# A change to a kernel

A Trainium2 kernel in Tile. Each change is traced through the code before it is run; then its result is given, and at the end why.

## The inputs

From the reference program:

~~~python
D_MODEL = 2048
BATCH = 1
SEQ = 256
DEPTH = 1
CHUNK = 64
HEAD_DIM = 64
D_SSD = D_MODEL
D_RWKV = D_MODEL
D_MIX = D_SSD + D_RWKV
SSD_HEADS = D_SSD // HEAD_DIM
SSD_GROUPS = 4
SSD_HPG = SSD_HEADS // SSD_GROUPS
SSD_STATE = 128
CONV_WIDTH = 4
D_XBC = D_SSD + 2 * SSD_GROUPS * SSD_STATE
RWKV_HEADS = D_RWKV // HEAD_DIM
DECAY_LORA = 96
AAA_LORA = 96
GATE_LORA = 256
D_RWKV_IN = 3 * D_RWKV + DECAY_LORA + AAA_LORA + GATE_LORA
D_IN = D_SSD + D_XBC + SSD_HEADS + D_RWKV_IN
D_FF = -(-8 * D_MODEL // (3 * 256)) * 256
RMS_EPS = 1e-6
GATED_NORM_EPS = 1e-5
GN_EPS = 64e-5
kernel_name = "hymba_style_ssd_rwkv7_hybrid_block"
_first_inputs = setup_inputs
_narrow_inputs = setup_inputs
~~~

The reference program's inputs, by name, type and shape:

~~~text
x: float32 [1, 256, 2048]
norm1_g: float32 [1, 2048]
w_in: float32 [1, 2048, 11744]
ssd_conv_w: float32 [1, 4, 3072]
ssd_conv_b: float32 [1, 3072]
ssd_dt_bias: float32 [1, 32]
ssd_A_log: float32 [1, 32]
ssd_D: float32 [1, 32]
ssd_norm_g: float32 [1, 2048]
rwkv_mu: float32 [1, 6592]
rwkv_w0: float32 [1, 2048]
rwkv_w2: float32 [1, 96, 2048]
rwkv_a0: float32 [1, 2048]
rwkv_a2: float32 [1, 96, 2048]
rwkv_g2: float32 [1, 256, 2048]
rwkv_k_k: float32 [1, 2048]
rwkv_k_a: float32 [1, 2048]
rwkv_r_k: float32 [1, 2048]
rwkv_gn_w: float32 [1, 2048]
rwkv_gn_b: float32 [1, 2048]
w_out: float32 [1, 4096, 2048]
norm2_g: float32 [1, 2048]
w_gate: float32 [1, 2048, 5632]
w_up: float32 [1, 2048, 5632]
w_down: float32 [1, 5632, 2048]
norm_f_g: float32 [2048]
~~~

## The kernel

This version passes the check below. Parts that the changes do not touch are left out, as marked.

~~~python
import heapq
from collections import deque
from contextlib import ExitStack
import concourse.bass as bass
import concourse.tile as tile
from concourse import mybir
from concourse.masks import make_identity
from concourse._compat import with_exitstack
F32 = mybir.dt.float32
F32R = mybir.dt.float32r
AF = mybir.ActivationFunctionType
ALU = mybir.AluOpType
AX = mybir.AxisListType
P = 128
T = 256
# ... lines 16 to 27 left out
class Side:
# ... lines 29 to 32 left out
    def at(self, tick, fn):
        heapq.heappush(self.q, (self.clock + tick, self.n, fn))
# ... lines 35 to 38 left out
    def tick(self):
        self.clock += 1
        while self.q and self.q[0][0] <= self.clock:
            heapq.heappop(self.q)[2]()
# ... lines 43 to 46 left out
def tile_hybrid_block(ctx: ExitStack, tc: tile.TileContext, x, norm1_g, w_in, conv_w, conv_b, dt_bias, A_log, D_skip,
                      ssd_norm_g, mu, w0, w2, a0, a2, g2, k_k, k_a, r_k, gn_w, gn_b, w_out, norm2_g, w_gate, w_up,
                      w_down, norm_f_g, out):
    nc = tc.nc
    PS = bass.MemoryType.PSUM
    x = x[0]
    out = out[0]
    w_in, conv_w, w2, a2, g2 = w_in[0], conv_w[0], w2[0], a2[0], g2[0]
    w_out, w_gate, w_up, w_down = w_out[0], w_gate[0], w_up[0], w_down[0]
    const = ctx.enter_context(tc.tile_pool(name="const", bufs=1))
    big = ctx.enter_context(tc.tile_pool(name="big", bufs=1))
    wpool = ctx.enter_context(tc.tile_pool(name="wpool", bufs=3))
    mm = ctx.enter_context(tc.tile_pool(name="mm", bufs=4, space=PS))
    mx = ctx.enter_context(tc.tile_pool(name="mx", bufs=4, space=PS))
    dram = ctx.enter_context(tc.tile_pool(name="dram", bufs=2, space=bass.MemoryType.DRAM))
    side = Side()
    def mmt(name):
        return mm.tile([P, 2, T], F32, name=name, tag="mm")
    def mxt(name):
        return mx.tile([P, 512], F32, name=name, tag="mx")
    def bc(ap, n):
        return ap.unsqueeze(ap.ndim).broadcast_to(list(ap.shape) + [n])
    h = big.tile([P, 2, D], F32, name="h")
    xv = x.rearrange("(b p) d -> p b d", p=P)
    ident = const.tile([P, P], F32, name="ident")
    make_identity(nc, ident)
    def constcol(val, name):
        t = const.tile([P, 1], F32, name=name)
        nc.vector.memset(t, val)
        return t
# ... lines 77 to 82 stand in the diff
    init = init_st.enter_context(tc.tile_pool(name="init", bufs=1))
    rown = init.tile([16, P], F32, name="rown")
    nc.sync.dma_start(out=rown, in_=norm1_g[0].rearrange("(r c) -> r c", c=P))
    for b in range(2):
        for n in range(2):
            nc.sync.dma_start(out=h[:, b, n * 1024:(n + 1) * 1024], in_=xv[:, b, n * 1024:(n + 1) * 1024])
    rows = [init.tile([P, P], F32, name=f"rows{i}") for i in range(3)]
    def load_rows(i, r0, vec, n):
        nc.gpsimd.dma_start(out=rows[i][r0:r0 + n], in_=vec.rearrange("(r c) -> r c", c=P))
    nc.vector.memset(rows[1], 0.0)
    nc.vector.memset(rows[2], 0.0)
    N2, NS, CB, GD, WD, AD = 0, 16, 32, 56, 58, 59
    load_rows(1, N2, norm2_g[0], 16)
    load_rows(1, NS, ssd_norm_g[0], 16)
    load_rows(1, CB, conv_b[0], 24)
    load_rows(1, GD, mu[0, 6336:6592], 2)
    nc.gpsimd.dma_start(out=rows[1][WD:WD + 1, 0:96], in_=mu[0:1, 6144:6240])
    nc.gpsimd.dma_start(out=rows[1][AD:AD + 1, 0:96], in_=mu[0:1, 6240:6336])
    MU, W0, A0, KK, KA, RK = 0, 48, 64, 80, 96, 112
    load_rows(0, MU, mu[0, 0:6144], 48)
    for r0, v in ((W0, w0), (A0, a0), (KK, k_k), (KA, k_a), (RK, r_k)):
        load_rows(0, r0, v[0], 16)
    for j in range(4):
        load_rows(2, 24 * j, conv_w[j], 24)
    colN = const.tile([P, 16], F32, name="colN")
    ps = mxt("ps_cols")
    nc.tensor.transpose(out=ps[:, :16], in_=rown, identity=ident[:16, :16])
    nc.vector.tensor_copy(colN, ps[:, :16])
    colA = const.tile([P, P], F32, name="colA")
    colB = const.tile([P, P], F32, name="colB")
    colC = const.tile([P, P], F32, name="colC")
    def split(raw):
        hi = wpool.tile(list(raw.shape), F32R, name="whi", tag="whi", bufs=4)
        lo = wpool.tile(list(raw.shape), F32R, name="wlo", tag="wlo", bufs=4)
        nc.scalar.copy(hi, raw)
        nc.vector.tensor_tensor(lo, raw, hi.bitcast(F32), ALU.subtract)
        return hi, lo
    uh = ul = None
    ssq = [const.tile([P, 2, 4], F32, name=f"ssq{i}") for i in range(3)]
    rstd = [const.tile([P, 2], F32, name=f"rstd{i}") for i in range(3)]
    def square(i, pool, b, n, eng):
        src = h[:, b, n * 512:(n + 1) * 512]
        acc = ssq[i][:, b, n:n + 1]
        if eng == "act":
            nc.scalar.activation(pool.tile([P, 512], F32, name="sq_a"), src, AF.Square, accum_out=acc)
        else:
            nc.vector.scalar_tensor_tensor(pool.tile([P, 512], F32, name="sq_v"), src, 1.0, src, ALU.mult, ALU.mult,
                                           accum_out=acc)
    def finish(i, b):
        r = rstd[i][:, b:b + 1]
        nc.vector.tensor_reduce(r, ssq[i][:, b], axis=AX.X, op=ALU.add)
        nc.scalar.activation(r, r, AF.Sqrt, bias=eps6, scale=1.0 / D)
        nc.vector.reciprocal(r, r)
        return r
    def to_channels(i, gcol, pool):
        nonlocal uh, ul
        uh = big.tile([P, KT, T], F32R, name="uh")
        ul = big.tile([P, KT, T], F32R, name="ul")
        for n in range(4):
            xn = []
            for b in range(2):
                t = pool.tile([P, 512], F32, name="n_x", bufs=4)
                nc.vector.tensor_scalar(t, h[:, b, n * 512:(n + 1) * 512], rstd[i][:, b:b + 1], None, ALU.mult)
                xn.append(t)
            for k2 in range(2):
                ps = mxt("ps_n").rearrange("p (a t) -> p a t", a=2)
# ... lines 149 to 152 left out
                for j in range(2):
                    k = 4 * n + 2 * k2 + j
                    g = gcol[:, k:k + 1]
                    nc.scalar.activation(uh[:, k], ps[:, j], AF.Copy, scale=g)
                    nc.vector.scalar_tensor_tensor(ul[:, k], ps[:, j], g, uh[:, k].bitcast(F32), ALU.mult,
                                                   ALU.subtract)
    def load_a(w, cols, k0):
        raw = wpool.tile([P, 4, 256], F32, name="raw", tag="raw", bufs=4)
        wv = w.rearrange("(k p) c -> p k c", p=P)
        for at, n, c in cols:
            nc.sync.dma_start(out=raw[:, :, at:at + n], in_=wv[:, k0:k0 + 4, c:c + n])
        return raw
    def gemm_a(w, cols, name):
        ps = mmt(name)
        for k0 in range(0, KT, 4):
# ... lines 168 to 177 left out
            side.tick()
        return ps
    def gemm_b(w, r0, c0, acts, name):
        ps = [mmt(name).rearrange("p a t -> p (a t)") for _ in range(2)]
        n = len(acts)
        wv = w[r0:r0 + n * P, c0:c0 + 512].rearrange("(k p) c -> p k c", p=P)
        for k0 in range(0, n, 2):
            raw = wpool.tile([P, 2, 512], F32, name="raw", tag="raw", bufs=4)
            nc.sync.dma_start(out=raw, in_=wv[:, k0:k0 + 2])
            hi, lo = split(raw)
            for k in range(2):
                kt = k0 + k
                first, last = kt == 0, kt == n - 1
                ah, al = acts[kt]
                for b in range(2):
                    s = slice(b * P, (b + 1) * P)
                    nc.tensor.matmul(ps[b], ah[:, s], hi[:, k], start=first, stop=False)
                    nc.tensor.matmul(ps[b], ah[:, s], lo[:, k], start=False, stop=False)
                    nc.tensor.matmul(ps[b], al[:, s], hi[:, k], start=False, stop=last)
            side.tick()
        return ps
    def add_out(w, r0, ys, then=None):
        acts = [(yh[:, k], yl[:, k]) for yh, yl in ys for k in range(2)]
        for n in range(4):
            ps = gemm_b(w, r0, n * 512, acts, "ps_o")
            for b in range(2):
                d = h[:, b, n * 512:(n + 1) * 512]
                nc.vector.tensor_tensor(d, ps[b], d, ALU.add)
                if then is not None:
                    then(b, n)
    for b in range(2):
        for n in range(4):
            square(0, init, b, n, ("act", "vec")[n % 2])
        finish(0, b)
    to_channels(0, colN, init)
    for r, c in ((rows[1], colB), (rows[0], colA), (rows[2], colC)):
        ps = mxt("ps_cols")
        nc.tensor.transpose(out=ps[:, :P], in_=r, identity=ident)
        nc.vector.tensor_copy(c, ps[:, :P])
    init_st.close()
    trimask = const.tile([P, P], F32, name="trimask")
    nc.gpsimd.memset(trimask, 1.0)
    nc.gpsimd.affine_select(out=trimask, in_=trimask, compare_op=ALU.is_ge, fill=0.0, base=0, pattern=[[1, P]],
                            channel_multiplier=-1)
    mask2 = const.tile([P, 2, 64], F32, name="mask2")
    nc.gpsimd.memset(mask2, 1.0)
    for hh in range(2):
        for s in range(2):
            m = mask2[hh * 64:(hh + 1) * 64, s]
            nc.gpsimd.affine_select(out=m, in_=m, compare_op=ALU.is_gt if s == 0 else ALU.is_ge, fill=0.0,
                                    base=0, pattern=[[1, 64]], channel_multiplier=-1)
    sel = const.tile([P, 2, P], F32, name="sel")
    nc.vector.memset(sel, 0.0)
    for s in range(2):
        for hh in range(2):
            a = hh * 64
            nc.vector.tensor_tensor(sel[:, s, a + 32 * s:a + 32 * s + 32], ident[:, a:a + 32], ident[:, a + 32:a + 64],
                                    ALU.add)
    bmask = const.tile([P, 4], F32, name="bmask")
    nc.vector.tensor_reduce(bmask, ident[:, 0:64].rearrange("p (b t) -> p b t", t=16), axis=AX.X, op=ALU.add)
    bm2 = const.tile([P, 4], F32, name="bm2")
    nc.vector.tensor_reduce(bm2, ident[:, 64:128].rearrange("p (b t) -> p b t", t=16), axis=AX.X, op=ALU.add)
    nc.vector.tensor_tensor(bmask, bmask, bm2, ALU.add)
    pmask = const.tile([P, 2], F32, name="pmask")
    nc.vector.tensor_tensor(pmask, bmask[:, 0:2], bmask[:, 2:4], ALU.add)
    hmask = const.tile([P, 2], F32, name="hmask")
    nc.vector.tensor_tensor(hmask, bmask[:, 0:4:2], bmask[:, 1:4:2], ALU.add)
    msk16 = const.tile([P, 32], F32, name="msk16")
    nc.vector.memset(msk16, 0.0)
    nc.vector.tensor_copy(msk16[:, 0:16], pmask[:, 1:2].broadcast_to([P, 16]))
    smask = const.tile([P, 8, 64], mybir.dt.bfloat16, name="smask")
    nc.vector.memset(smask, 1.0)
    nc.vector.memset(smask[:, :, 0:1], 0.0)
    omA = const.tile([P, 48], F32, name="omA")
    nc.vector.tensor_scalar(omA, colA[:, MU:MU + 48], -1.0, 1.0, ALU.mult, ALU.add)
    omB = const.tile([P, 4], F32, name="omB")
    nc.vector.tensor_scalar(omB, colB[:, GD:GD + 4], -1.0, 1.0, ALU.mult, ALU.add)
    hwa = const.tile([P, 48], F32, name="hwa")
    nc.vector.tensor_scalar(hwa[:, 0:32], colA[:, W0:W0 + 32], 0.5, None, ALU.mult)
    nc.vector.tensor_scalar(hwa[:, 32:48], colA[:, KA:KA + 16], 0.5, None, ALU.mult)
    oka = const.tile([P, 16], F32, name="oka")
    nc.vector.tensor_scalar(oka, hwa[:, 32:48], -1.0, 1.0, ALU.mult, ALU.add)
    lora = ctx.enter_context(tc.tile_pool(name="lora", bufs=1))
    wd_t = lora.tile([96, T], F32, name="wd_t")
    ad_t = lora.tile([96, T], F32, name="ad_t")
    gd_t = lora.tile([P, 2, T], F32, name="gd_t")
    dt_c = lora.tile([P, T], F32, name="dt_c")
    def shift(dst, ps, om, m, n=P):
        nc.scalar.activation(dst, ps, AF.Copy, scale=om)
        nc.vector.scalar_tensor_tensor(dst[:, 1:], ps[:, :T - 1], m, dst[:, 1:], ALU.mult, ALU.add)
    ps = gemm_a(w_in, [(0, 96, CWD), (96, 32, CDT), (128, 128, CAD)], "ps_l0")
# ... lines 269 to 272 left out
    ps = gemm_a(w_in, [(0, 256, CGD)], "ps_l1")
    for j in range(2):
        shift(gd_t[:, j], ps[:, j], omB[:, j:j + 1], colB[:, GD + j:GD + j + 1])
    nc.scalar.activation(gd_t, gd_t, AF.Tanh, scale=0.5)
    nc.vector.tensor_scalar(gd_t, gd_t, 0.5, 0.5, ALU.mult, ALU.add)
    ssdc = ctx.enter_context(tc.tile_pool(name="ssdc", bufs=1))
# ... lines 279 to 283 left out
    cs_d = dram.tile([32, T], F32, name="cs_d", bufs=1)
    def dt_steps():
# ... lines 286 to 288 left out
        def s1():
            ps = mxt("ps_dt")
            for b in range(2):
                nc.tensor.transpose(out=ps[:, b * P:(b + 1) * P], in_=dt_c[:, b * P:(b + 1) * P], identity=ident)
            pv = ps[:, :T].rearrange("p (b c) -> p b c", b=2)[:, :, 96:128]
            nc.vector.tensor_tensor(v[0], pv, dtb[:, 0].unsqueeze(1).broadcast_to(mid), ALU.add)
            nc.scalar.activation(nA, dtb[:, 1], AF.Exp)
            nc.vector.scalar_tensor_tensor(v[1], v[0], -1.0, v[0], ALU.mult, ALU.max)
            nc.scalar.activation(v[1], v[1], AF.Exp, scale=-1.0)
            nc.vector.tensor_scalar(v[2], v[1], 2.0, None, ALU.add)
            nc.vector.reciprocal(v[2], v[2])
            nc.vector.tensor_tensor(v[1], v[1], v[2], ALU.mult)
            nc.vector.tensor_tensor(v[2], v[1], v[1], ALU.mult)
        def s2():
            nc.vector.tensor_scalar(v[3], v[2], 1.0 / 17, 1.0 / 15, ALU.mult, ALU.add)
            for c in (13, 11, 9, 7, 5, 3, 1):
                nc.vector.tensor_tensor(v[3], v[3], v[2], ALU.mult)
                nc.vector.tensor_scalar(v[3], v[3], 1.0 / c, None, ALU.add)
            nc.vector.scalar_tensor_tensor(v[3], v[3], 2.0, v[1], ALU.mult, ALU.mult)
            nc.vector.scalar_tensor_tensor(dt, v[0], 0.0, v[3], ALU.max, ALU.add)
            nc.vector.tensor_tensor(v[0], dt, nA.unsqueeze(1).broadcast_to(mid), ALU.mult)
            nc.vector.tensor_scalar(v[0], v[0], -1.0, None, ALU.mult)
        def s3():
            ps = mxt("ps_cs")
            ps2 = mxt("ps_cs2")
# ... lines 314 to 317 left out
            cst = pp.tile([32, T], F32, name="cst", tag="tmp", bufs=1)
            nc.vector.tensor_copy(cst, ps2[:32, :T])
            nc.sync.dma_start(out=cs_d, in_=cst)
        return [s1, s2, s3]
    side.spread(dt_steps(), 0, 4)
    ypool = ctx.enter_context(tc.tile_pool(name="ypool", bufs=2))
    est = ExitStack()
    rp = est.enter_context(tc.tile_pool(name="rp", bufs=1))
    pst = ExitStack()
    pp = pst.enter_context(tc.tile_pool(name="pp", bufs=1, side="right"))
    yq = deque()
    NCH = 8
    def rwkv_pair(pi, st):
        cb0 = 2 * pi
        def tl(name, shape=(P, 2, T), bufs=1, tag=None):
            return rp.tile(list(shape), F32, name=name, tag=tag or name, bufs=bufs)
        def pl(name, shape=(P, 2, T), bufs=1):
            return pp.tile(list(shape), F32, name=name, tag=name, bufs=bufs)
        def col(c, base, j):
            return c[:, base + cb0 + j:base + cb0 + j + 1]
        def ch(t):
            return t.rearrange("p b (c t) -> p (b c) t", c=4)
        def load():
            c0 = cb0 * P
            st["w2"] = pl("w2s", (96, 256))
            st["a2"] = pl("a2s", (96, 256))
            nc.sync.dma_start(out=st["w2"], in_=w2[:, c0:c0 + 256])
            nc.sync.dma_start(out=st["a2"], in_=a2[:, c0:c0 + 256])
        def load2():
            c0 = cb0 * P
            st["g2"] = tl("g2s", (P, 2, 256))
            nc.sync.dma_start(out=st["g2"], in_=g2[:, c0:c0 + 256].rearrange("(k p) c -> p k c", p=P))
            st["gnw"] = tl("gnw", (P, 2, 64))
            st["gnb"] = tl("gnb", (P, 2, 64))
            for t, src in ((st["gnw"], gn_w), (st["gnb"], gn_b)):
                s = src[0, c0:c0 + 256].rearrange("(b h v) -> h b v", h=2, v=64)
                for hh in range(2):
                    nc.sync.dma_start(out=t[hh * 64:(hh + 1) * 64], in_=s[hh].partition_broadcast(64))
        def decay():
            ps = mxt("ps_lw").rearrange("p (b t) -> p b t", b=2)
            th = pl("th")
            for j in range(2):
# ... lines 360 to 366 stand in the diff
            pr = pl("pr", (P, NCH, 65))
            nc.gpsimd.memset(pr[:, :, 0:1], 1.0)
            nc.scalar.activation(pr[:, :, 1:65], ch(cst), AF.Exp, scale=-DECAY)
            pin = pl("pin")
            nc.scalar.activation(pin, cst, AF.Exp, scale=DECAY)
            pt = tl("pt", (P, NCH), 3)
            nc.vector.tensor_copy(pt, pr[:, :, 64])
            st["pr"], st["pin"], st["pt"] = pr, pin, pt
        def rate():
            ps = mxt("ps_la").rearrange("p (b t) -> p b t", b=2)
            ta = pl("ta")
            for j in range(2):
                nc.tensor.matmul(ps[:, j], st["a2"][:, j * P:(j + 1) * P], ad_t, start=True, stop=True)
            for j in range(2):
                nc.scalar.activation(ta[:, j], ps[:, j], AF.Tanh, bias=col(hwa, 16, j), scale=0.5)
            st["ta"] = ta
        def keys():
            k, ta = st["k"], st["ta"]
# ... lines 385 to 392 stand in the diff
            q, kp, ta, pin = (st[n] for n in ("q", "kp", "ta", "pin"))
            nc.vector.scalar_tensor_tensor(ta, ta, 1.0, q, ALU.add, ALU.mult)
            bt = tl("bt")
            nc.vector.tensor_tensor(bt, ta, pin, ALU.mult)
            kt = tl("kt")
            nc.vector.tensor_tensor(kt, kp, pin, ALU.mult)
            st["bt"], st["kt"] = bt, kt
        def keysum():
            red = tl("red", (P, 2, NCH, 2), 2)
            sq = pl("tmp")
            nc.scalar.activation(sq, st["q"], AF.Square)
            headsum(red[:, 0], sq)
            st["red"] = red
        def headsum(dst, src):
            tr = pl("tmp2", (P, NCH, 64))
            nc.vector.transpose(tr.rearrange("p c t -> p (c t)"), src.rearrange("p b t -> p (b t)"))
            nc.vector.tensor_reduce(dst.rearrange("p c s -> p (c s)"),
                                    tr.rearrange("p c (s t) -> p (c s) t", t=32), axis=AX.X, op=ALU.add)
        def recept():
            ar = tl("ar", (P, NCH, 2, 64), 2)
            nc.vector.tensor_tensor(ar[:, :, 0], ch(st["q"]), st["pr"][:, :, 0:64], ALU.mult)
            nc.vector.tensor_tensor(ar[:, :, 1], ch(st["r"]), st["pr"][:, :, 1:65], ALU.mult)
            st["ar"] = ar
        def sums():
            red, r, kp = st["red"], st["r"], st["kp"]
            rk = pl("tmp")
            for j in range(2):
                nc.vector.scalar_tensor_tensor(rk[:, j], r[:, j], col(colA, RK, j), kp[:, j], ALU.mult, ALU.mult)
            headsum(red[:, 1], rk)
            ps = mxt("ps_sum")
# ... lines 423 to 425 left out
            nn = tl("nn", (P, NCH), 3)
            nc.vector.tensor_scalar(nn, po[:, 0], 1e-24, -2.0, ALU.max, ALU.mult)
            nc.vector.reciprocal(nn, nn)
            bon = tl("bon", (P, NCH), 3)
            nc.vector.tensor_copy(bon, po[:, 1])
            st["nn"], st["bon"] = nn, bon
        def hd(t, hh):
            return t[hh * 64:(hh + 1) * 64]
        def swap(dst, src, tmp):
# ... lines 435 to 439 left out
            for hh in range(2):
                for a in range(2):
                    p0, p1 = hh * 64 + 32 * a, hh * 64 + 32 * (1 - a)
                    nc.scalar.copy(dv[p0:p0 + 32, :, 1 - a], tv[p1:p1 + 32, :, a])
        def tok(name, key):
            def f():
                src = st[key]
                st[name] = tl(name, (P, NCH, 64), 2)
                swap(st[name], ch(src), pl("tmp2", (P, NCH, 64)))
            return f
        def amat(name, key, half):
            def f():
                if half == 0:
                    st[name] = tl(name, (P, NCH, 2, 64), 2)
                dst = st[name]
                src = ch(st[key])
                ps = mxt("ps_a").rearrange("p (c t) -> p c t", c=4)
                for c in range(4):
                    for hh in range(2):
                        nc.tensor.matmul(hd(ps, hh)[:, c], hd(src, hh)[:, half * 4 + c],
                                         hd(st["ar"], hh)[:, half * 4 + c].rearrange("p a t -> p (a t)"),
                                         start=True, stop=True)
                nc.vector.tensor_tensor(dst[:, half * 4:half * 4 + 4].rearrange("p c a t -> p c (a t)"), ps,
                                        mask2.rearrange("p a t -> p (a t)").unsqueeze(1).broadcast_to([P, 4, P]),
                                        ALU.mult)
                if name == "atb":
                    d = dst[:, half * 4:half * 4 + 4, 0]
                    nc.vector.tensor_tensor(d, d, bc(st["nn"][:, half * 4:half * 4 + 4], 64), ALU.mult)
            return f
        def inv_out():
            tm = tl("t1", (P, NCH, 4, 16), 2)
            nc.vector.tensor_tensor(tm, st["atb"][:, :, 0].rearrange("p c (b t) -> p c b t", t=16),
                                    bc(bmask, 16).unsqueeze(1).broadcast_to([P, NCH, 4, 16]), ALU.mult)
            dg = tl("dg", (P, NCH, 16))
            nc.vector.tensor_reduce(dg, tm.rearrange("p c b t -> p c t b"), axis=AX.X, op=ALU.add)
            sc = dram.tile([NCH, P, 16], F32, name="sc_n")
# ... lines 476 to 483 left out
        def inv_level(s):
            def f():
                nb, xb = st["nb"], st["xb"]
                nm = 8 // s
                def blocks(t, at, swap):
                    v = t[:, :nm * 34 * s].rearrange("p (m x) -> p m x", m=nm)[:, :, at:at + 16 * s]
# ... lines 490 to 499 left out
                if s == 2:
                    cut = [(slice(0, nm), r) for r in range(s)]
                    shp = [64, nm, s, s]
                    tv = tt[:, :nm * s * s].rearrange("p (r m c) -> p m r c", r=s, c=s)
                else:
                    cut = [(m, slice(0, s)) for m in range(nm)]
                    shp = [64, s, s, s]
                    tv = tt[:, :nm * s * s].rearrange("p (m r c) -> p m r c", r=s, c=s)
                tj = tv.rearrange("p m j c -> p m c j")
                def product(out, a, b):
                    for m, r in cut:
# ... lines 511 to 515 left out
                        nc.vector.tensor_reduce(out[:, m, r], pv, axis=AX.X, op=ALU.add)
# ... lines 517 to 519 left out
        def inv_in():
# ... lines 521 to 523 left out
            for key, src in (("XT", xbt), ("X", xv)):
                sc = dram.tile([NCH, P, 16], F32, name="sc_" + key)
                nc.sync.dma_start(out=sc.rearrange("c (x i) t -> (c x) i t", i=16), in_=src)
                cm = tl("cm", (P, NCH, 16), 2)
                nc.sync.dma_start(out=cm, in_=sc.rearrange("c p t -> p c t"))
                dst = tl(key, (P, NCH, 32))
                shp = [P, NCH, 2, 16]
                nc.vector.tensor_tensor(dst.rearrange("p c (b t) -> p c b t", t=16),
                                        cm.unsqueeze(2).broadcast_to(shp),
                                        bc(pmask, 16).unsqueeze(1).broadcast_to(shp), ALU.mult)
                st[key] = dst
        def blocks32(out, lhs, rhs, rows):
            for c in range(NCH):
# ... lines 537 to 540 left out
        def psb():
            return mxt("ps_b")[:, :NCH * 32].rearrange("p (c t) -> p c t", t=32)
        def lev16a():
            ps = psb()
            at = st["atb"][:, :, 0].rearrange("p c (m t) -> p c m t", m=2)
            for m in range(2):
                blocks32(ps, at[:, :, m], st["X"], [(h0 + 32 * m, h0 + 32 * m) for h0 in (0, 64)])
            t1 = tl("t1s", (P, NCH, 32))
            nc.vector.tensor_tensor(t1, ps, msk16.unsqueeze(1).broadcast_to([P, NCH, 32]), ALU.mult)
            st["t1"] = t1
        def lev16b():
            psx = psb()
            pst_ = psb()
            blocks32(pst_, st["t1"], st["XT"], D4)
            blocks32(psx, st["XT"], st["t1"], D2)
            for h0 in (0, 64):
                xx = st["X"][h0:h0 + 32]
                nc.vector.tensor_tensor(xx, psx[h0:h0 + 32], xx, ALU.add)
            nc.vector.tensor_tensor(st["XT"], pst_, st["XT"], ALU.add)
        def lev32a():
            ps = psb()
            blocks32(ps, st["atb"][:, :, 0, 32:64], st["X"], [(0, 32), (64, 96)])
            t1 = tl("t1s", (P, NCH, 32))
            for h0 in (32, 96):
                nc.scalar.copy(t1[h0:h0 + 32], ps[h0:h0 + 32])
            st["t1"] = t1
            xf = tl("XF", (P, NCH, 2, 32), 2)
            shp = [P, NCH, 2, 32]
            nc.vector.tensor_tensor(xf, st["XT"].unsqueeze(2).broadcast_to(shp),
                                    bc(hmask, 32).unsqueeze(1).broadcast_to(shp), ALU.mult)
            st["XF"] = xf
        def lev32b():
            ps = psb()
            blocks32(ps, st["t1"], st["XT"], [(32, 0), (96, 64)])
            for h0 in (0, 64):
                nc.scalar.copy(st["XF"][h0:h0 + 32, :, 1], ps[h0:h0 + 32])
            st["XF"] = st["XF"].rearrange("p c s t -> p c (s t)")
        def step_r(c):
            def f():
                ps = mxt("ps_r").rearrange("p (b t) -> p b t", b=8)
# ... lines 581 to 594 stand in the diff
                        nc.tensor.matmul(hd(ps, hh)[:, j], hd(st["XF"], hh)[:, 4 * j + c], hd(rs, hh)[:, j],
                                         start=True, stop=True)
                ws = tl("ws", (P, 2, 64), 2)
                nc.vector.tensor_tensor(ws, ps[:, 0:2], bc(st["nn"][:, c::4], 64), ALU.mult)
                st["ws"] = ws
            return f
        def step_s(c):
            def f():
                ws = st["ws"]
                if c < 3:
                    ps = mxt("ps_s").rearrange("p (b t) -> p b t", b=8)
                    for j in range(2):
                        cc = 4 * j + c
                        for hh in range(2):
                            nc.tensor.matmul(hd(ps, hh)[:, j], hd(st["ktt"], hh)[:, cc], hd(st["vt"], hh)[:, cc],
                                             start=True, stop=False)
                        for hh in range(2):
                            nc.tensor.matmul(hd(ps, hh)[:, j], hd(st["btt"], hh)[:, cc], hd(ws, hh)[:, j],
                                             start=False, stop=True)
                    sn = tl("sn", (P, 2, 64), 2)
                    pt = st["pt"][:, c::4]
                    if c:
                        nc.vector.tensor_tensor(sn, ps[:, 0:2], st["S"], ALU.add)
# ... lines 618 to 657 stand in the diff
                nc.vector.tensor_tensor(yj, yj, st["gnb"][:, j].unsqueeze(1).broadcast_to([P, 4, 64]), ALU.add)
            vb = tl("ysq", (P, NCH, 64))
            nc.vector.tensor_tensor(vb, st["vt"], bc(st["bon"], 64), ALU.mult)
            nc.vector.tensor_tensor(Y, Y, vb, ALU.add)
        def final():
            yc = tl("yc", (P, NCH, 64), tag="ysq")
            swap(yc, st["Y"], tl("ysw", (P, NCH, 64), 2, tag="t1"))
            psg = mxt("ps_g").rearrange("p (b t) -> p b t", b=2)
            for j in range(2):
                for kk in range(2):
                    nc.tensor.matmul(psg[:, j], st["g2"][:, kk, j * P:(j + 1) * P], gd_t[:, kk], start=kk == 0,
                                     stop=kk == 1)
            yo = yc.rearrange("p (b c) t -> p b (c t)", b=2)
            nc.vector.tensor_tensor(yo, psg, yo, ALU.mult)
            yh = ypool.tile([P, 2, T], F32R, name="yh")
            yl = ypool.tile([P, 2, T], F32R, name="yl")
            yq.append((yh, yl))
            nc.scalar.copy(yh, yo)
            nc.vector.tensor_tensor(yl, yo, yh.bitcast(F32), ALU.subtract)
        amats = [recept, sums, amat("atb", "bt", 0), amat("atb", "bt", 1), inv_out, amat("atk", "kt", 0),
                 amat("atk", "kt", 1)]
        inv = [inv_level(1), inv_level(2), inv_level(4), inv_level(8), inv_in, lev16a, lev16b, lev32a, lev32b]
        chain = [load2]
        for c in range(4):
            chain += [step_r(c), step_s(c)]
        chain += [gnorm, gnorm2, final]
        return dict(load=load, decay=decay, rate=rate, keys=keys, keys2=keys2, keysum=keysum, vt=tok("vt", "v"),
                    btt=tok("btt", "bt"), ktt=tok("ktt", "kt"), amats=amats, inv=inv, chain=chain)
    pairs = []
    def window(pi, ticks):
        if pi < 8:
            w = pairs[pi]
            w["load"]()
            for t, n in ((0.2, "decay"), (1.2, "rate"), (4.2, "keys"), (5.2, "keys2"), (6.2, "keysum"), (7.2, "btt"),
                         (8.2, "vt"), (9.2, "ktt")):
                side.at(t, w[n])
        if 0 < pi < 9:
            w = pairs[pi - 1]
            side.spread(w["amats"], 0, 4)
            side.spread(w["inv"], 5, ticks - 1)
        if pi > 1:
            side.spread(pairs[pi - 2]["chain"], 0, ticks - 1)
    def out_rwkv(pi):
        if pi >= 0:
            add_out(w_out, 2048 + pi * 256, [yq.popleft()])
    for pi in range(8):
        st = {}
        pairs.append(rwkv_pair(pi, st))
        window(pi, 16 if pi > 2 else 12)
        for i, (n, c) in enumerate((("k", CK), ("v", CV), ("r", CR))):
            ps = gemm_a(w_in, [(0, 256, c + pi * 256)], "ps_rkv")
            t = pp.tile([P, 2, T], F32, name="rkv", tag="t" + n, bufs=1)
            for j in range(2):
                m = ((c - CR) // P) + 2 * pi + j
                shift(t[:, j], ps[:, j], omA[:, m:m + 1], colA[:, MU + m:MU + m + 1])
            st[n] = t
# ... lines 714 to 726 stand in the diff
        for s in range(1, 4):
# ... lines 728 to 733 stand in the diff
    nc.scalar.activation(BC, BC, AF.Silu)
    out_rwkv(5)
    side.drain()
    window(9, 18)
    def ssd_group(g, xc, zs):
        st = {}
        def tl(name, shape, bufs=1, tag=None):
            return sp.tile(list(shape), F32, name=name, tag=tag or name, bufs=bufs)
        hs = slice(8 * g, 8 * g + 8)
        def prep():
            csb = tl("csb", (P, 8, T), 2)
            nc.sync.dma_start(out=csb, in_=cs_d[hs].unsqueeze(0).broadcast_to([P, 8, T]))
            st["csb"] = csb
            xt = tl("xt", (P, 2, 8, 64))
            for c in range(2):
                ps = mxt("ps_xt")
                for j in range(4):
                    nc.tensor.transpose(out=ps[:, j * P:(j + 1) * P], in_=xc[j // 2][:, j % 2, c * P:(c + 1) * P],
                                        identity=ident)
                nc.scalar.copy(xt[:, c].rearrange("p a b -> p (a b)"), ps)
            st["xt"] = xt
        def cbt():
            ps = mxt("ps_cb").rearrange("p (a t) -> p a t", a=4)
            for c in range(2):
                s = slice(c * P, (c + 1) * P)
                nc.tensor.matmul(ps[:, c], BC[:, 0, g, s], BC[:, 1, g, s], start=True, stop=True)
            nc.tensor.transpose(out=ps[:, 2], in_=BC[:, 0, g, 0:P], identity=ident)
# ... lines 761 to 763 left out
            nc.scalar.copy(bt, ps[:, 2])
            st["cb"], st["btok"] = cb, bt
        def lmat(c):
            def f():
                L = tl("L", (P, 8, P), 2)
                for e in range(8):
                    nc.vector.tensor_scalar(L[:, e], st["csb"][:, e, c * P:(c + 1) * P],
                                            cs[:, c, 8 * g + e:8 * g + e + 1], 0.0, ALU.subtract, ALU.min)
# ... lines 772 to 774 left out
                nc.vector.tensor_tensor(xd, st["xt"][:, c], bc(dt[:, c, hs], 64), ALU.mult)
                st["xd"] = xd
            return f
        def diag(c):
            def f():
                L = st["L"]
                nc.vector.tensor_tensor(L, L, st["cb"][:, c].unsqueeze(1).broadcast_to([P, 8, P]), ALU.mult)
                ps = mxt("ps_yd").rearrange("p (e v) -> p e v", e=8)
# ... lines 783 to 785 left out
                nc.vector.tensor_tensor(y, st["xt"][:, c], bc(dtb[:, 2, hs], 64), ALU.mult)
                nc.vector.tensor_tensor(y, ps, y, ALU.add)
                st["y"] = y
            return f
        def state():
            dec = tl("dec", (P, 8))
            nc.vector.tensor_tensor(dec, st["csb"][:, :, P - 1], cs[:, 0, hs], ALU.subtract)
            nc.scalar.activation(dec, dec, AF.Exp)
            xs = tl("xs", (P, 8, 64))
            nc.vector.tensor_tensor(xs, st["xd"], bc(dec, 64), ALU.mult)
            ps = mxt("ps_st")
            nc.tensor.matmul(ps, st["btok"], xs.rearrange("p e v -> p (e v)"), start=True, stop=True)
            sv = tl("sv", (P, 512))
            nc.scalar.copy(sv, ps)
            st["sv"] = sv
        def off():
            ec = tl("ec", (P, 8))
            nc.scalar.activation(ec, cs[:, 1, hs], AF.Exp)
            ps = mxt("ps_of").rearrange("p (e v) -> p e v", e=8)
            nc.tensor.matmul(ps, BC[:, 1, g, P:T], st["sv"], start=True, stop=True)
            t = tl("xs", (P, 8, 64))
            nc.vector.tensor_tensor(t, ps, bc(ec, 64), ALU.mult)
            nc.vector.tensor_tensor(st["y"], st["y"], t, ALU.add)
        def post(c):
            def f():
                y = st["y"].rearrange("p e v -> p (e v)")
                nc.vector.tensor_tensor(y, y, zs[:, c], ALU.mult)
                sq = tl("xs", (P, 8, 64))
                ss = tl("ss", (P, 1), 2)
                nc.scalar.activation(sq.rearrange("p e v -> p (e v)"), y, AF.Square, accum_out=ss)
                nc.scalar.activation(ss, ss, AF.Sqrt, bias=eps5, scale=1.0 / 512)
                nc.vector.reciprocal(ss, ss)
                nc.vector.tensor_scalar(y, y, ss, None, ALU.mult)
                ps = mxt("ps_yc").rearrange("p (a t) -> p a t", a=4)
                for j in range(4):
                    nc.tensor.transpose(out=ps[:, j], in_=y[:, j * P:(j + 1) * P], identity=ident)
                if c == 0:
                    st["yq"] = [tuple(ypool.tile([P, 2, T], F32R, name=n) for n in ("yh", "yl")) for _ in range(2)]
                    yq.extend(st["yq"])
                for j in range(4):
                    yh, yl = (t[:, j % 2, c * P:(c + 1) * P] for t in st["yq"][j // 2])
                    gg = colB[:, NS + 4 * g + j:NS + 4 * g + j + 1]
                    nc.scalar.activation(yh, ps[:, j], AF.Copy, scale=gg)
                    nc.vector.scalar_tensor_tensor(yl, ps[:, j], gg, yh.bitcast(F32), ALU.mult, ALU.subtract)
# ... lines 830 to 832 left out
    for g in range(4):
        xc = []
        for i in range(2):
            ps = gemm_a(w_in, [(0, 256, CXBC + g * 512 + i * 256)], "ps_xs")
            t = xz.tile([P, 2, T], F32, name="xc", tag=f"xc{i}")
# ... lines 838 to 843 left out
        else:
            add_out(w_out, (g - 2) * 512, [yq.popleft() for _ in range(2)])
        psz = gemm_b(w_in, 0, g * 512, uacts, "ps_z")
        zs = xz.tile([P, 2, 512], F32, name="zs")
        for b in range(2):
            nc.scalar.activation(zs[:, b], psz[b], AF.Silu)
        side.drain()
        if g == 0:
            est.close()
            est = ExitStack()
            sp = est.enter_context(tc.tile_pool(name="sp", bufs=1))
        side.spread(ssd_group(g, xc, zs), 0, 18 if g < 3 else 6)
    add_out(w_out, 2 * 512, [yq.popleft() for _ in range(2)])
    side.drain()
    npool = tc.alloc_tile_pool(name="npool", bufs=2, side="right")
    add_out(w_out, 3 * 512, [yq.popleft() for _ in range(2)], lambda b, n: square(1, npool, b, n, ("act", "vec")[b]))
    est.close()
# ... lines 861 to 864 left out
    xzst.close()
    fp = ctx.enter_context(tc.tile_pool(name="fp", bufs=2))
    gfb = fp.tile([P, D], F32, name="gfb", bufs=1)
    nc.gpsimd.dma_start(out=gfb, in_=norm_f_g.partition_broadcast(P))
    prev = None
    for j in range(D_FF // 512):
        acts = []
        for i in range(2):
            c = j * 512 + i * 256
            ah = fp.tile([P, 2, T], F32R, name="ah", bufs=5)
            al = fp.tile([P, 2, T], F32R, name="al", bufs=5)
            acts.append((ah, al))
            psg = gemm_a(w_gate, [(0, 256, c)], "ps_gt")
            sg = fp.tile([P, 2, T], F32, name="sg")
# ... lines 879 to 881 left out
            nc.scalar.copy(ah, sg)
            nc.vector.tensor_tensor(al, sg, ah.bitcast(F32), ALU.subtract)
# ... lines 884 to 888 left out
    ws = []
    for n in range(4):
        raw = wpool.tile([P, 2, 512], F32, name="raw", tag="raw", bufs=4)
        nc.sync.dma_start(out=raw, in_=w_down[r0:r0 + 256, n * 512:(n + 1) * 512].rearrange("(k p) c -> p k c", p=P))
        hi = fp.tile([P, 2, 512], F32R, name="dhi", bufs=4)
        lo = fp.tile([P, 2, 512], F32R, name="dlo", bufs=4)
        nc.scalar.copy(hi, raw)
        nc.vector.tensor_tensor(lo, raw, hi.bitcast(F32), ALU.subtract)
        ws.append((hi, lo))
    ov = out.rearrange("(b p) d -> p b d", p=P)
    for b in range(2):
        s = slice(b * P, (b + 1) * P)
        hg = []
        for n, (hi, lo) in enumerate(ws):
# ... lines 903 to 908 left out
            nc.vector.tensor_tensor(h[:, b, c], ps, h[:, b, c], ALU.add)
            square(2, fp, b, n, "act")
            if b == 0 and n == 0:
                nc.scalar.activation(warm, ssq[2][:, 0, 0:1], AF.Sqrt)
            t = fp.tile([P, 512], F32, name="hg", bufs=8)
# ... lines 914 to 916 left out
        for n in range(4):
            c = slice(n * 512, (n + 1) * 512)
            t = hg[n]
            if n % 2:
                nc.scalar.activation(t, t, AF.Copy, scale=r)
# ... lines 922 to 928 left out
def kernel(**inputs):
# ... lines 930 to 936 left out
    for name in _INS:
        a = _np.ascontiguousarray(inputs[name])
        arrays[f"in_{name}_dram"] = a
        args.append(nc.dram_tensor(f"in_{name}_dram", a.shape, _mybir.dt.from_np(a.dtype), kind="ExternalInput").ap())
    for i, (shape, dtype) in enumerate(_OUTS):
        dt = _mybir.dt.from_np(_np.dtype(dtype))
        args.append(nc.dram_tensor(f"out_{i}_dram", shape, dt, kind="ExternalOutput").ap())
# ... lines 944 to 947 left out
~~~

## The check

Each version is built for the chip and then run in the instruction-level simulator with its race detector on. The run must end, and the outputs must be finite and agree with the reference within bounds. A version can fail by a data race, a semaphore race, a deadlock, NaN or inf, wrong values, a read of memory that it has not written, or a refusal by the build. The simulator fills memory that was never written with NaN and refuses most reads of bytes that still belong to an earlier tile. Tile gives a tile its slot at its first write; tiles of one tag take their slots in the order in which the code first writes them, while other ready work may be reordered; a deadlock over slots is found when the kernel is built. The race detector takes semaphore waits and drains, with what follows from them, as order. Queue order serves between TensorE's matmuls and transposes, except in the row-tile case below; on another engine it does not order a compute instruction's write after an earlier compute instruction's read, whatever the distance. It also counts as data races, when nothing orders them, two engines on one PSUM bank and 32-partition quadrant, reads included; two matmuls from different row tiles of one tiling mode into one bank and quadrant; and two Pool instructions in which different Q7 cores both read or both write the same 16 partitions, the cores being counted from each operand's start partition. A wait on an engine's compute instruction covers its earlier compute instructions. Most reads of SBUF or PSUM bytes last written under another tensor's name are refused, padding included.

## Change 1, to the kernel above

~~~diff
--- before.py
+++ after.py
@@ -77,6 +77,7 @@
     eps6 = constcol(1e-6, "eps6")
     eps5 = constcol(1e-5, "eps5")
     epsg = constcol(64e-5, "epsg")
+    half = constcol(0.5, "half")
     warm = const.tile([P, 1], F32, name="warm")
     nc.scalar.activation(warm, eps6, AF.Sqrt)
     init_st = ExitStack()
@@ -360,7 +361,7 @@
                 nc.tensor.matmul(ps[:, j], st["w2"][:, j * P:(j + 1) * P], wd_t, start=True, stop=True)
             for j in range(2):
                 nc.scalar.activation(th[:, j], ps[:, j], AF.Tanh, bias=col(hwa, 0, j), scale=0.5)
-            nc.vector.tensor_scalar(th, th, 0.5, 0.5, ALU.mult, ALU.add)
+            nc.scalar.activation(th, th, AF.Identity, bias=half, scale=0.5)
             cst = th
             nc.vector.tensor_tensor_scan(cst.rearrange("p b t -> p (b t)"), smask.rearrange("p a b -> p (a b)"),
                                          th.rearrange("p b t -> p (b t)"), 0.0, ALU.mult, ALU.add)
@@ -385,8 +386,8 @@
             q = pl("q")
             kp = pl("kp")
             for j in range(2):
-                nc.vector.tensor_scalar(q[:, j], k[:, j], col(colA, KK, j), None, ALU.mult)
-                nc.vector.tensor_scalar(kp[:, j], ta[:, j], col(hwa, 32, j), col(oka, 0, j), ALU.mult, ALU.add)
+                nc.scalar.activation(q[:, j], k[:, j], AF.Copy, scale=col(colA, KK, j))
+                nc.scalar.activation(kp[:, j], ta[:, j], AF.Identity, bias=col(oka, 0, j), scale=col(hwa, 32, j))
             nc.vector.tensor_tensor(kp, kp, k, ALU.mult)
             st["q"], st["kp"] = q, kp
         def keys2():
@@ -581,14 +582,17 @@
                 for j in range(2):
                     cc = 4 * j + c
                     for hh in range(2):
-                        nc.tensor.matmul(hd(ps, hh)[:, j], hd(st["atk"], hh)[:, cc, 0], hd(st["vt"], hh)[:, cc],
-                                         start=True, stop=c == 0)
+                        nc.tensor.matmul(ps[:, 2 * j + hh], hd(st["atk"], hh)[:, cc].rearrange("p a t -> p (a t)"),
+                                         hd(st["vt"], hh)[:, cc], start=True, stop=c == 0)
                     if c:
                         for hh in range(2):
-                            nc.tensor.matmul(hd(ps, hh)[:, j], hd(st["ar"], hh)[:, cc, 0], hd(st["S"], hh)[:, j],
-                                             start=False, stop=True)
+                            nc.tensor.matmul(ps[:, 2 * j + hh],
+                                             hd(st["ar"], hh)[:, cc].rearrange("p a t -> p (a t)"),
+                                             hd(st["S"], hh)[:, j], start=False, stop=True)
+                st["ry"] = ps
                 rs = tl("rs", (P, 2, 64), 2)
-                nc.scalar.copy(rs, ps[:, 0:2])
+                for hh in range(2):
+                    nc.scalar.copy(hd(rs, hh), ps[0:64, hh:4:2])
                 ps = mxt("ps_w").rearrange("p (b t) -> p b t", b=8)
                 for j in range(2):
                     for hh in range(2):
@@ -618,40 +622,34 @@
                         nc.vector.tensor_tensor(sn, sn, bc(pt, 64), ALU.mult)
                     else:
                         nc.vector.tensor_tensor(sn, ps[:, 0:2], bc(pt, 64), ALU.mult)
-                ps = mxt("ps_y").rearrange("p (b t) -> p b t", b=8)
+                ps = st["ry"]
                 for j in range(2):
-                    cc = 4 * j + c
                     for hh in range(2):
-                        nc.tensor.matmul(hd(ps, hh)[:, j], hd(st["atk"], hh)[:, cc, 1], hd(st["vt"], hh)[:, cc],
-                                         start=True, stop=False)
-                    for hh in range(2):
-                        nc.tensor.matmul(hd(ps, hh)[:, j], hd(st["atb"], hh)[:, cc, 1], hd(ws, hh)[:, j],
-                                         start=False, stop=c == 0)
-                    if c:
-                        for hh in range(2):
-                            nc.tensor.matmul(hd(ps, hh)[:, j], hd(st["ar"], hh)[:, cc, 1], hd(st["S"], hh)[:, j],
-                                             start=False, stop=True)
+                        nc.tensor.matmul(ps[64:P, 2 * j + hh], hd(st["atb"], hh)[:, 4 * j + c, 1], hd(ws, hh)[:, j],
+                                         start=False, stop=True)
                 if c == 0:
                     st["Y"] = tl("Y", (P, NCH, 64))
-                nc.scalar.copy(st["Y"][:, c::4], ps[:, 0:2])
+                for hh in range(2):
+                    nc.scalar.copy(hd(st["Y"], hh)[:, c::4], ps[64:P, hh:4:2])
                 if c < 3:
                     st["S"] = sn
             return f
         def gnorm():
             Y = st["Y"]
             mv = tl("mv", (P, 2, NCH), 2)
-            nc.vector.tensor_reduce(mv[:, 0], Y, axis=AX.X, op=ALU.add)
-            nc.vector.tensor_scalar(mv[:, 0], mv[:, 0], 1.0 / 64, None, ALU.mult)
-            nc.vector.tensor_tensor(Y, Y, bc(mv[:, 0], 64), ALU.subtract)
+            nm, rs = mv[:, 0], mv[:, 1]
+            nc.vector.tensor_reduce(nm, Y, axis=AX.X, op=ALU.add)
+            nc.vector.tensor_scalar(nm, nm, -1.0 / 64, None, ALU.mult)
             sq = tl("ysq", (P, NCH, 64))
-            nc.scalar.activation(sq, Y, AF.Square)
-            nc.vector.tensor_reduce(mv[:, 1], sq, axis=AX.X, op=ALU.add)
-            nc.scalar.activation(mv[:, 1], mv[:, 1], AF.Sqrt, bias=epsg, scale=1.0 / 64)
-            nc.vector.reciprocal(mv[:, 1], mv[:, 1])
-            st["mv"] = mv
+            for c in range(NCH):
+                nc.scalar.activation(sq[:, c], Y[:, c], AF.Square, bias=nm[:, c:c + 1], accum_out=rs[:, c:c + 1])
+            nc.scalar.activation(rs, rs, AF.Sqrt, bias=epsg, scale=1.0 / 64)
+            nc.vector.reciprocal(rs, rs)
+            nc.vector.tensor_tensor(nm, nm, rs, ALU.mult)
+            for c in range(NCH):
+                nc.scalar.activation(Y[:, c], Y[:, c], AF.Identity, bias=nm[:, c:c + 1], scale=rs[:, c:c + 1])
         def gnorm2():
-            Y, mv = st["Y"], st["mv"]
-            nc.vector.tensor_tensor(Y, Y, bc(mv[:, 1], 64), ALU.mult)
+            Y = st["Y"]
             for j in range(2):
                 yj = Y[:, 4 * j:4 * j + 4]
                 nc.vector.tensor_tensor(yj, yj, st["gnw"][:, j].unsqueeze(1).broadcast_to([P, 4, 64]), ALU.mult)
@@ -714,13 +712,7 @@
         out_rwkv(pi - 3)
         side.drain()
     window(8, 20)
-    side.tick()
-    side.tick()
-    pst.close()
     xzst = ExitStack()
-    bcp = xzst.enter_context(tc.tile_pool(name="bcp", bufs=1, side="right"))
-    xz = xzst.enter_context(tc.tile_pool(name="xz", bufs=2, side="right"))
-    BC = bcp.tile([P, 2, 4, T], F32, name="BC")
     def conv(dst, ps, blk):
         w = [colC[:, 24 * j + blk:24 * j + blk + 1] for j in range(4)]
         nc.scalar.activation(dst, ps, AF.Identity, bias=colB[:, CB + blk:CB + blk + 1], scale=w[3])
@@ -728,6 +720,11 @@
             nc.vector.scalar_tensor_tensor(dst[:, s:], ps[:, :T - s], w[3 - s], dst[:, s:], ALU.mult, ALU.add)
     for i in range(4):
         ps = gemm_a(w_in, [(0, 256, CXBC + 2048 + i * 256)], "ps_bc")
+        if i == 0:
+            pst.close()
+            bcp = xzst.enter_context(tc.tile_pool(name="bcp", bufs=1, side="right"))
+            xz = xzst.enter_context(tc.tile_pool(name="xz", bufs=2, side="right"))
+            BC = bcp.tile([P, 2, 4, T], F32, name="BC")
         for j in range(2):
             b = 2 * i + j
             conv(BC[:, b // 4, b % 4], ps[:, j], 16 + b)
~~~

### Trace

1. The hunks in order:
   - A `half` [128,1] constant is added (const pool, 4 B per partition).
   - In `decay`, the affine on `th` moves from VectorE to ScalarE, with bias `half`.
   - In `keys`, `q` and `kp` move to ScalarE, with per-partition scale and bias.
   - In `step_r`, the outputs widen to `ps[:, 2 * j + hh]` (all 128 partitions, slots 0 to 3 of one mx bank) and the stationary widens to 64x128. The tile is kept as `st["ry"]`, and `rs` is copied from partitions 0-63.
   - In `step_s`, `ps_y` goes. One matmul per (j, hh) adds into `ps[64:P, 2 * j + hh]`, and `Y` is copied from partitions 64-127.
   - In `gnorm`, the mean subtraction, square and scale use per-chunk ScalarE operations, and `mv` leaves `st`.
   - The two bare `side.tick()` calls go. `pst.close()` and the pools `bcp`, `xz` and tile `BC` move behind the first `ps_bc` gemm.

2. `half` is written by `constcol`'s memset before any read. Its space growth is tiny. `nc.scalar.activation(th, th, AF.Identity, bias=half, scale=0.5)` runs in place over exactly the same elements and gives 0.5*th+0.5, as before. Its reader, the scan on VectorE, is a Tile-tracked dependency. This hunk closes.

3. In `keys`, `q = k * col(colA, KK, j)` and `kp = ta * hwa + oka` use [128,1] pointer operands in SBUF, which the Trainium skill (ScalarE: Activation LUTs) allows as scale and bias. `hwa` and `oka` are written before any window. The formulas match the removed ones.

4. Shapes in `step_r`: `hd(st["atk"], hh)[:, cc]` is [64, 2, 64], rearranged to [64, 128]. The moving operand `hd(st["vt"], hh)[:, cc]` is [64, 64]. The output `ps[:, 2j+hh]` is [128, 64], 256 B per partition at byte 256*(2j+hh) of the 2 KiB bank. Rows 0-63 of the output hold half 0 (the old `ps_r`) and rows 64-127 hold half 1 (the old `ps_y` term). The algebra is right, and the `ar` widening matches it.

5. Question: which row tiles write the bank, now that the output no longer follows `hh`? At c=0, j=0:
   - hh=0 reads operands at SBUF partitions 0-63, so it is the row tile at 0, and it writes `ps[:, 0]`, quadrants 0-3.
   - hh=1 reads partitions 64-127, so it is the row tile at 64, and it writes `ps[:, 1]`, quadrants 0-3 of the same bank.
   
   The removed code wrote `hd(ps, hh)[:, j]`, which put row tile 0 in quadrants 0-1 and row tile 64 in quadrants 2-3. The two never met. Both new matmuls have K=64 and M=128, hence one tiling mode.

6. Is there an order between them? No instruction of another engine stands between the two calls, and their operands (`atk`, `vt`) were all written before. Tile leaves two TensorE instructions to queue order. The check accepts queue order between TensorE instructions except across row tiles. The Trainium skill (PSUM page) says the same of the chip: two TensorE writes from different row tiles of one mode into one bank and quadrant raise a collision. Disjoint columns do not help, since the rule is by bank and quadrant. This is an unordered pair on the first trip, and it recurs at j=1 and in the `ar`/`S` pairs for c=1 to 3.

7. `step_s` has the same shape. `ps[64:P, 2 * j + hh]` is written from `hd(st["atb"], hh)` and `hd(ws, hh)`, so row tiles 0 and 64 both target quadrants 2-3 of the `ry` bank, back to back. The finding repeats there.

8. Written-bits in that bank: `start=True` clears the whole 2 KiB bank in every quadrant written. At c=0 the order is col 0 start, col 1 start (clears col 0), col 2 start (clears 0 and 1), col 3 start (clears 0, 1 and 2). `step_s` with `start=False` then finds the bits of cols 0-2 clear on partitions 64-127 and overwrites the `atk`/`vt` term. Col 3 alone accumulates.

9. At c=1 and j=0, the start of hh=1 clears col 0's bits before the `ar`/`S` matmul for hh=0, which overwrites its partial sum. Col 1 accumulates properly. The j=1 starts then clear cols 0 and 1, so `step_s` overwrites those. Trips c=2 and c=3 go the same way. Finite wrong values would therefore follow even without the race.

10. The copies: `nc.scalar.copy(hd(rs, hh), ps[0:64, hh:4:2])` takes slots 0,2 or 1,3, i.e. j=0,1, giving [64, 2, 64] on both sides. The `Y` copy from `ps[64:P, hh:4:2]` goes into `[:, c::4]`, also two chunks. Start partitions 0 and 64 with 64 lanes are no wider a move than the pattern of the 32-lane shifting copies in `swap`. ScalarE reads PSUM legally.

11. Slots: `ry` now lives from `step_r` to the end of `step_s`, one of 4 mx slots. `ps_w` and `ps_s` are transient, as are the tiles of side steps between. Allocation is from a free pool, so three slots stay available. No cycle appears in the printed lines.

12. `gnorm`: `nm` = -mean. Square with bias `nm` gives the squared deviation, and `accum_out` fills every `rs[:, c]` for c=0..7 before Sqrt. Then `nm*rs` as bias and `rs` as scale give (Y-mean)*rstd. All of it is written before it is read. `gnorm2` no longer needs `mv`.

13. `pst.close()` moves later. The first `ps_bc` gemm ticks four times where two bare ticks stood. The last `pp` user of window 8 is `sums` (`pl("tmp")`, `pl("tmp2")`), second of seven amats spread over ticks 0 to 4, and it is issued before the close. `BC` is made before `conv` writes it. The body of `spread` is left out, but nothing here points to a fault.

14. Ranking: the row-tile conflict of steps 5-6 is present on every schedule, first in `step_r(0)` of the first pair. The bit clearing of steps 8-9 is equally certain but would surface only when outputs are compared. The forecast is that the race detector reports a PSUM conflict between the hh=0 and hh=1 matmuls.

Verdict before the run: it fails with a data race (chance of passing: 3 in 100).

### Result

The version failed with a data race.

~~~text
PsumBankConflict: PSUM bank conflict (core 0): PE WRITE(ps_r_1875) and the earlier PE WRITE(ps_r_1875) both use PSUM bank 6, partitions 0-31, and nothing orders them: the earlier instruction is PE instruction #1024 and engine PE is only synchronized with PE instructions through #990. PSUM collision: two Tensor Engine matmuls from different row tiles (stationary operands at SBUF partitions 0 and 64, tiling mode 64x128) write the same PSUM bank quadrant (partitions 0-127 and 0-127) without ordering. The PE array runs different row tiles of one tiling mode concurrently; on trn2 this is NRT error 1004 (PSUM_COLLISION) at 4 or more fp32 columns per matmul and silently wrong sums at 1-2 columns.
Prior Instruction I-1876 :  PE Matmult out=[dt.float32@ps_r_1875_set:[[512, 128], [1, 64]]] in=[dt.float32@vt_959_set:[[512, 64], [1, 64]], dt.float32@atk_1267_set:[[1024, 64], [1, 128]]] start_tensor_calc=True stop_tensor_calc=True tile_size=(64, 128) tile_position=(0, 0) 
Current Instruction I-1877 :  PE Matmult out=[dt.float32@ps_r_1875_set+64:[[512, 128], [1, 64]]] in=[dt.float32@vt_959_set+32768:[[512, 64], [1, 64]], dt.float32@atk_1267_set+65536:[[1024, 64], [1, 128]]] start_tensor_calc=True stop_tensor_calc=True tile_size=(64, 128) tile_position=(64, 0) 
~~~

## Trying a fix

Steps 5 and 6 found it: I-1876 and I-1877, row tiles 0 and 64, share `ps_r_1875`, bank 6. Step 7's pair in `step_s` needs the same cure, one tile per `hh`; steps 8 and 9 also require one `start=True` per bank.

~~~diff
--- before.py
+++ after.py
@@ -579,19 +579,19 @@
         def step_r(c):
             def f():
-                ps = mxt("ps_r").rearrange("p (b t) -> p b t", b=8)
+                ry = [mxt("ps_r").rearrange("p (b t) -> p b t", b=8) for _ in range(2)]
                 for j in range(2):
                     cc = 4 * j + c
                     for hh in range(2):
-                        nc.tensor.matmul(ps[:, 2 * j + hh], hd(st["atk"], hh)[:, cc].rearrange("p a t -> p (a t)"),
-                                         hd(st["vt"], hh)[:, cc], start=True, stop=c == 0)
+                        nc.tensor.matmul(ry[hh][:, j], hd(st["atk"], hh)[:, cc].rearrange("p a t -> p (a t)"),
+                                         hd(st["vt"], hh)[:, cc], start=j == 0, stop=c == 0)
                     if c:
                         for hh in range(2):
-                            nc.tensor.matmul(ps[:, 2 * j + hh],
+                            nc.tensor.matmul(ry[hh][:, j],
                                              hd(st["ar"], hh)[:, cc].rearrange("p a t -> p (a t)"),
                                              hd(st["S"], hh)[:, j], start=False, stop=True)
-                st["ry"] = ps
+                st["ry"] = ry
                 rs = tl("rs", (P, 2, 64), 2)
                 for hh in range(2):
-                    nc.scalar.copy(hd(rs, hh), ps[0:64, hh:4:2])
+                    nc.scalar.copy(hd(rs, hh), ry[hh][0:64, 0:2])
                 ps = mxt("ps_w").rearrange("p (b t) -> p b t", b=8)
                 for j in range(2):
@@ -623,13 +623,13 @@
                     else:
                         nc.vector.tensor_tensor(sn, ps[:, 0:2], bc(pt, 64), ALU.mult)
-                ps = st["ry"]
+                ry = st["ry"]
                 for j in range(2):
                     for hh in range(2):
-                        nc.tensor.matmul(ps[64:P, 2 * j + hh], hd(st["atb"], hh)[:, 4 * j + c, 1], hd(ws, hh)[:, j],
+                        nc.tensor.matmul(ry[hh][64:P, j], hd(st["atb"], hh)[:, 4 * j + c, 1], hd(ws, hh)[:, j],
                                          start=False, stop=True)
                 if c == 0:
                     st["Y"] = tl("Y", (P, NCH, 64))
                 for hh in range(2):
-                    nc.scalar.copy(hd(st["Y"], hh)[:, c::4], ps[64:P, hh:4:2])
+                    nc.scalar.copy(hd(st["Y"], hh)[:, c::4], ry[hh][64:P, 0:2])
                 if c < 3:
                     st["S"] = sn
~~~

Each bank now sees one row tile. Its only `start=True`, at j=0, clears all columns; j=1 overwrites on clear bits, and `step_s` adds on set bits. Two of four `mx` slots stay held between the steps; printed side steps need at most two more, as in `lev16b`, so no slot deadlock is expected. The remaining risks are left-out lines and accumulation after a stop flag. They weigh little, so a pass is likely. Chance of passing: 85 in 100.

The patched version stopped with an error in the simulator.

~~~text
RuntimeError: I-1879: start=False matmul into ps_r_1875 outside an open accumulation group in that PSUM bank (none started, already stopped, or the data belongs to another group): missing start=True?
~~~

### A second try, on top of the first

The bank conflict no longer shows, but the first patch fell short in its group flags. I-1879 is likely the j=1, `hh` 0 `atk` matmul of `step_r(0)`: it carries `start=False`, while the j=0 matmul into `ps_r_1875` had already closed the group with `stop=c == 0`. For c above 0 the `ar` matmul closes it likewise, and the `atb` matmuls of `step_s` also join closed groups. One group kept open over both steps would be read midway by the `rs` copy. A repair must instead start and stop each (j, `hh`) group within its step. The `atb` product then needs its own PSUM tile, added to the `ry` half already copied into `Y`, since VectorE takes only one PSUM tensor input.

~~~diff
--- before.py
+++ after.py
@@ -584,5 +584,5 @@
                     for hh in range(2):
                         nc.tensor.matmul(ry[hh][:, j], hd(st["atk"], hh)[:, cc].rearrange("p a t -> p (a t)"),
-                                         hd(st["vt"], hh)[:, cc], start=j == 0, stop=c == 0)
+                                         hd(st["vt"], hh)[:, cc], start=True, stop=c == 0)
                     if c:
                         for hh in range(2):
@@ -624,12 +624,15 @@
                         nc.vector.tensor_tensor(sn, ps[:, 0:2], bc(pt, 64), ALU.mult)
                 ry = st["ry"]
+                ps = mxt("ps_y").rearrange("p (b t) -> p b t", b=8)
                 for j in range(2):
                     for hh in range(2):
-                        nc.tensor.matmul(ry[hh][64:P, j], hd(st["atb"], hh)[:, 4 * j + c, 1], hd(ws, hh)[:, j],
-                                         start=False, stop=True)
+                        nc.tensor.matmul(hd(ps, hh)[:, j], hd(st["atb"], hh)[:, 4 * j + c, 1], hd(ws, hh)[:, j],
+                                         start=True, stop=True)
                 if c == 0:
                     st["Y"] = tl("Y", (P, NCH, 64))
                 for hh in range(2):
                     nc.scalar.copy(hd(st["Y"], hh)[:, c::4], ry[hh][64:P, 0:2])
+                yc = st["Y"][:, c::4]
+                nc.vector.tensor_tensor(yc, ps[:, 0:2], yc, ALU.add)
                 if c < 3:
                     st["S"] = sn
~~~

Every group now opens and closes in its step; the j=1 start clears bits of finished columns only, leaving their data. Row tiles 0 and 64 meet in no quadrant: `ry` has a bank each, and `ps_y` splits by `hd`. Two `ry` slots plus `ps_s` or `ps_y` stay within four. Later left-out lines and the moved `pst.close()` remain as smaller risks, since neither run reached them in the simulator. Chance of passing: 88 in 100.

The patched version passed the check.

The run confirms that each row tile with its own `ry` bank, and groups closed within a step, satisfy the check; it was not run on a chip. The patch cures the fault but gives up accumulating the `atb` term in `ry`: `ps_y` returns, with a VectorE add and a second held bank. "one `start=True` per bank" overstates: it concerns only a form in which `step_s` still adds into `ry`, and each `ry` bank now has two. "must instead" overstates as well, for a chip: one group kept open was not tried, and the Trainium skill's PSUM page allows a synchronised read of a partial sum. "`ps_s` or `ps_y`" undercounts: for c below 3 `step_s` makes both, so all four `mx` slots can be held, which is still within the pool.

## Why change 1 failed

The deciding rule is stated in the message and on the Trainium skill's PSUM page: two matmuls from different row tiles of one tiling mode may not write one PSUM bank and quadrant unordered. Before the change, `hd(ps, hh)[:, j]` kept the row tiles on separate quadrants.

The first patch's run adds a rule of the simulator, as its message puts it: a matmul with `start=False`, written as these are, needs an accumulation group still open in its bank. An earlier `stop=True` closes it.

A chip would likely be harmed: with 64 fp32 columns per matmul, the message and the page both give error 1004 (not run).

The trace in hindsight. The forecast was right. Steps 5 and 6 decided it, and step 7 holds as well.

Step 10 is false in one comparison: the new copies move 64 lanes by 64 partitions when source and destination halves differ, which is wider than the 32-lane, 32-partition moves in `swap`. The patched version keeps such copies, so nothing turned on it.

Recounted, step 8's overwrite of columns 0 to 2 holds at c=0 by the written-bits, and the overwrites of step 9 hold by the same bits for c=1 to 3. Step 9's "Finite wrong values would therefore follow" is doubtful for the simulator, and so is step 14 where it says that this "would surface only when outputs are compared". The `step_s` matmuls of change 1 use `start=False` after every group in the bank was stopped, and the first patch's run shows that the simulator refuses such a matmul. The wrong values themselves were never reached (not run). The patched version lacks that fault: each `ry[hh]` column finishes its group before the next `start=True`, and the `atb` term is added on VectorE.

Step 13 rested on left-out lines: the four ticks need `KT` and the gemm body, and the last `pp` user needs the hidden inversion lines. The patched version keeps the moved `pst.close()` and passed, which supports the step's conclusion but not its count.

To carry over. When a change widens matmul outputs so that their partitions no longer follow the operands' start partition, list each matmul's row tile against its PSUM bank and quadrants, and see that different row tiles of one tiling mode are ordered wherever they meet. Also check that no later `start=True` in the same bank and quadrant clears a column that is still accumulating, and, for the simulator, that every `start=False` matmul written as these are finds its group still open.
